# A change to a kernel

A Trainium2 kernel in Tile for eight cores. Each change is traced through the code before it is run; then its result is given, and at the end why.

## The inputs

From the reference program:

~~~python
D_MODEL = 2048
BATCH = 1
SEQ = 256
DEPTH = 1
GRID_W = 64
MEM_LEN = 256
Q_BLOCK = 128
ROPE_THETA = 10000.0
A_HEADS = 8
A_KV_HEADS = 2
A_GROUP = A_HEADS // A_KV_HEADS
A_HEAD_DIM = 128
A_WIDTH = A_HEADS * A_HEAD_DIM
B_HEADS = 8
B_Q_RANK = 512
B_KV_RANK = 512
B_NOPE = 128
B_ROPE = 64
B_V = 128
B_WIDTH = B_HEADS * B_V
MIX_WIDTH = A_WIDTH + B_WIDTH
COLS_QA = A_HEADS * A_HEAD_DIM
COLS_KA = A_KV_HEADS * A_HEAD_DIM
COLS_VA = A_KV_HEADS * A_HEAD_DIM
COLS_CQ = B_Q_RANK
COLS_CKV = B_KV_RANK
COLS_KR = B_ROPE
IN_COLS = COLS_QA + COLS_KA + COLS_VA + COLS_CQ + COLS_CKV + COLS_KR
SPLITS = (COLS_QA,
          COLS_QA + COLS_KA,
          COLS_QA + COLS_KA + COLS_VA,
          COLS_QA + COLS_KA + COLS_VA + COLS_CQ,
          COLS_QA + COLS_KA + COLS_VA + COLS_CQ + COLS_CKV)
MEM_HEADS = 4
MEM_HEAD_DIM = 128
MEM_WIDTH = MEM_HEADS * MEM_HEAD_DIM
D_FF = 4 * D_MODEL
ALPHA = (2.0 * DEPTH) ** 0.25
BETA = (8.0 * DEPTH) ** -0.25
LN_EPS = 1e-5
def setup_float32(seed: int = 0) -> dict:
    key = jax.random.key(0)
    ks = jax.random.split(key, 24)
    f32 = jnp.float32
    def w(k, fan_in, fan_out, scale=1.0):
        return jax.random.normal(k, (DEPTH, fan_in, fan_out), f32) * (fan_in ** -0.5) * scale
    def gain(k, n):
        return 1.0 + 0.02 * jax.random.normal(k, (DEPTH, n), f32)
    def bias(k, n):
        return 0.02 * jax.random.normal(k, (DEPTH, n), f32)
    return {
        "x": jax.random.normal(ks[0], (BATCH, SEQ, D_MODEL), f32),
        "mem": jax.random.normal(ks[1], (BATCH, MEM_LEN, D_MODEL), f32),
        "w_in": w(ks[2], D_MODEL, IN_COLS),
        "g_qa": gain(ks[3], A_HEAD_DIM),
        "g_ka": gain(ks[4], A_HEAD_DIM),
        "g_cq": gain(ks[5], B_Q_RANK),
        "w_uq": w(ks[6], B_Q_RANK, B_HEADS * (B_NOPE + B_ROPE)),
        "g_ckv": gain(ks[7], B_KV_RANK),
        "w_ukv": w(ks[8], B_KV_RANK, B_HEADS * (B_NOPE + B_V)),
        "w_out": w(ks[9], MIX_WIDTH, D_MODEL, BETA),
        "ln1_g": gain(ks[10], D_MODEL),
        "ln1_b": bias(ks[11], D_MODEL),
        "mem_ln_g": gain(ks[12], D_MODEL),
        "mem_ln_b": bias(ks[13], D_MODEL),
        "w_q_mem": w(ks[14], D_MODEL, MEM_WIDTH),
        "w_kv_mem": w(ks[15], D_MODEL, 2 * MEM_WIDTH),
        "w_o_mem": w(ks[16], MEM_WIDTH, D_MODEL, BETA),
        "ln2_g": gain(ks[17], D_MODEL),
        "ln2_b": bias(ks[18], D_MODEL),
        "w_mlp_in": w(ks[19], D_MODEL, D_FF, BETA),
        "w_mlp_out": w(ks[20], D_FF, D_MODEL, BETA),
        "ln3_g": gain(ks[21], D_MODEL),
        "ln3_b": bias(ks[22], D_MODEL),
    }
def setup_float32(seed=0):
    import zlib
    import numpy as np
    out = dict(_drawn_inputs(seed))
    spreads = {}
    factors = {'g_qa': 8.0,
     'g_ka': 8.0,
     'g_cq': 8.0,
     'g_ckv': 8.0,
     'ln1_g': 2.848,
     'ln1_b': 2.895,
     'mem_ln_g': 8.0,
     'mem_ln_b': 26.151,
     'ln2_g': 7.607,
     'ln2_b': 7.651,
     'ln3_g': 7.657,
     'ln3_b': 7.822}
    for name, (base, spread) in spreads.items():
        noise = np.random.default_rng([zlib.crc32(name.encode()), seed]).standard_normal(out[name].shape)
        drawn = base * np.exp(spread * noise) if base else spread * noise
        out[name] = __import__('jax').numpy.asarray(drawn.astype(out[name].dtype))
    for name, factor in factors.items():
        out[name] = (out[name] * factor).astype(out[name].dtype)
    return out
def setup_inputs():
    return {k: jnp.asarray(v).astype(jnp.bfloat16) for k, v in setup_float32(0).items()}
~~~

## The kernel

This version passes the check below.

~~~python
import math
from contextlib import ExitStack
import numpy as np
from concourse import mybir, bass
BF = mybir.dt.bfloat16
F32 = mybir.dt.float32
FR = mybir.dt.float32r
F16 = mybir.dt.float16
A = mybir.AluOpType
AF = mybir.ActivationFunctionType
AX = mybir.AxisListType
ALPHA = 2.0 ** 0.25
def input_shard_spec():
    r = ("core_a", "core_b", "hbm")
    return {
        "mem": (None, r, None),
        "w_uq": (None, None, r),
        "w_ukv": (None, None, r),
        "w_kv_mem": (None, None, r),
        "w_mlp_in": (None, None, r),
        "w_mlp_out": (None, r, None),
    }
def _consts():
    def table(rot, fn, signed):
        q = rot // 4
        f = (10000.0 ** (-np.arange(q, dtype=np.float32) / q)).astype(np.float32)
        t = np.zeros((rot, 64), np.float32)
        t[:rot // 2, :4] = np.repeat(fn(np.arange(4, dtype=np.float32)[None] * f[:, None]), 2, 0)
        col = np.arange(64, dtype=np.float32).reshape(2, 2, 16).transpose(1, 0, 2).reshape(64)
        t[rot // 2:] = np.repeat(fn(col[None] * f[:, None]), 2, 0)
        if signed:
            t[0::2] *= -1
        return t
    trig = np.concatenate([table(128, np.cos, False), table(128, np.sin, True),
                           np.concatenate([table(64, np.cos, False), table(64, np.sin, True)], 0)], 1)
    p = np.arange(128)
    ident = np.eye(128)
    perm = (p[:, None] == (p[None, :] ^ 1)) * 1.0
    dup = ((p[:, None] % 64) == (p[None, :] % 64)) * 1.0
    blk = ((p[:, None] % 32) == (p[None, :] % 32)) * (1.0 / 2048)
    m = np.arange(32)
    sel = [((p[:, None] % 16) == (m[None, :] % 16)) * ((m[None, :] // 16) == t) for t in range(2)]
    order = ((p[None, :] % 64 // 16) * 32 + p[None, :] // 64 * 16 + p[None, :] % 16 == p[:, None]) * 1.0
    return trig.astype(np.float32), np.concatenate([ident, perm, dup, blk] + sel + [order], 1)
def kernel(tc, ins, outs):
    nc = tc.nc
    G = [list(range(8))]
    out = outs[0][0]
    import ml_dtypes
    trig_np, cf_np = _consts()
    selj_np = (np.arange(4)[:, None] == np.arange(128)[None] // 32).astype(ml_dtypes.bfloat16)
    selj_d = nc.inline_tensor(selj_np, name="selj_c")
    m = np.arange(32)
    own_np = np.stack([np.concatenate([(np.arange(128)[:, None] == 32 * (c % 4) + m[None]) * (a == c // 4) for a in range(2)], 1) for c in range(8)]).astype(ml_dtypes.bfloat16)
    grp_np = np.repeat(np.arange(8)[:, None] // 4 == np.arange(2), 128, 0).astype(ml_dtypes.bfloat16)
    own_d = nc.inline_tensor(np.concatenate([own_np.reshape(1024, 64), grp_np], 1), name="own_c")
    trig_d = nc.inline_tensor(trig_np, name="trig_c")
    cf_d = nc.inline_tensor(cf_np.astype(ml_dtypes.bfloat16), name="cf_c")
    v, s, g, pe = nc.vector, nc.scalar, nc.gpsimd, nc.tensor
    nc.scalar.preload_act_table_set("natural_log_exp_and_others")
    with tc.manual_schedule(), tc.tile_pool(name="sb", bufs=1) as P, tc.tile_pool(name="ps", bufs=8, space=bass.MemoryType.PSUM) as PS:
        def T(shape, dt, name, tag=None, bufs=None):
            kw = {}
            if tag:
                kw["tag"] = tag
            if bufs:
                kw["bufs"] = bufs
            return P.tile(shape, dt, name=name, **kw)
        def psum(shape, dt, name):
            return PS.tile(shape, dt, name=name, tag="b")
        dma = nc.sync.dma_start
        pending = []
        def gate(inst):
            pending[:] = [inst]
        def load(dst, src):
            i = dma(dst, src)
            if pending:
                tc.add_manual_dep(i.ins, pending[0].ins.name, mybir.DependencyInfo(mybir.DependencyClass.Sync, mybir.DependencyReason.DATA), reason="send first")
                pending.clear()
            return i
        def kview(src):
            return src.rearrange("(k p) c -> p k c", p=128)
        def xload(q):
            load(x_sb[:, :, q * 512:(q + 1) * 512], ins["x"][0, :, q * 512:(q + 1) * 512].rearrange("(t p) c -> p t c", p=128))
        cT = T([128, 8, 256], FR, "cT", "G8", 2)
        mT = T([128, 8, 512], F16, "mT", "G8", 2)
        kvT = T([128, 8, 256], F16, "kvT")
        recv = [T([128, 2048], F16, f"recv{t}", f"rc{t}") for t in range(2)]
        early = T([128, 8192], FR, "early", "w1", 1)
        kvp = early[0:64, 0:2048].rearrange("p (r f) -> p r f", r=8)
        psel = early[0:64, 2048:3072].rearrange("p (b i d) -> p b i d", b=2, i=4)
        ex = ExitStack()
        cc = ex.enter_context(tc.collective(replica_groups=G, shared_outs=[cT[:], mT[:], kvT[:], recv[0][:], recv[1][:], kvp], sems=7))
        def send(cc, i, dst, src, after=None, **pat):
            cc.remote_dma_broadcast_einops(dst, src, remote_sem=cc.sems[i], **pat)
            if after is not None:
                tc.add_manual_dep(cc.last_trigger.ins, after.ins.name, mybir.DependencyInfo(mybir.DependencyClass.Sync, mybir.DependencyReason.DATA), reason="turn")
            cc.wait_inc(cc.sems[i], 16, acquire=[dst])
        AG = dict(repeat="R p f -> S p R f")
        A2A = dict(rearrange="R (S p) f -> S (R p) f")
        x_sb = T([128, 2, 2048], BF, "x_sb", "L8", 6)
        xload(0)
        cf = T([128, 704], BF, "cf")
        load(cf[:], cf_d[:])
        for q in range(1, 4):
            xload(q)
        idb, selb, order = cf[:, 0:128], cf[:, 512:576], cf[:, 576:704]
        pid = nc.sync.partition_id()
        xT = T([128, 16, 256], BF, "xT", "L8", 6)
        win1 = T([128, 2, 16, 128], BF, "win1", "L8", 6)
        wkvp = T([128, 16, 64], BF, "wkvp")
        def wslice(dst, off, n):
            load(dst, kview(ins["w_in"][0, :, bass.ds(off, n)]))
        for kh in range(2):
            load(win1[:, 0, 8 * kh:8 * kh + 8], kview(ins["w_in"][0, 1024 * kh:1024 * kh + 1024, bass.ds(pid * 128 + 1536, 128)]))
        selj = T([4, 128], BF, "selj")
        load(selj[:], selj_d[:])
        vecs = {}
        LNV = ["mem_ln", "ln1", "ln2", "ln3"]
        def load_vec(i):
            vecs[i] = T([4, 2, 512], BF, f"vecs{i}", "vecs", 3)
            for e, sfx in enumerate("gb"):
                load(vecs[i][:, e, :], ins[LNV[i] + "_" + sfx][0].rearrange("(j f) -> j f", j=4))
        load_vec(0)
        load_vec(1)
        gv = T([128, 8], BF, "gv")
        gv2 = T([128, 2], BF, "gv2")
        with nc.allow_non_contiguous_dma("small vectors"):
            load(gv[:, 0:4], ins["g_cq"][0].rearrange("(k p) -> p k", p=128))
            load(gv[:, 4:8], ins["g_ckv"][0].rearrange("(k p) -> p k", p=128))
        wkr = T([128, 16, 128], BF, "wkr", "kr4")
        load(wkr[:, :, 0:64], kview(ins["w_in"][0, :, 2560:2624]))
        wuq_b = T([128, 4, 256], BF, "wuq_b")
        load(wuq_b[:, :, 0:192], kview(ins["w_uq"][0]))
        wukv_b = T([128, 4, 256], BF, "wukv_b")
        load(wukv_b[:], kview(ins["w_ukv"][0]))
        trs = T([128, 192], F32, "trs")
        load(trs[:], trig_d[:])
        wz = T([128, 512], BF, "wz")
        g.memset(wz[:], 0.0)
        onesf = T([128, 128], F32, "onesf")
        g.memset(onesf[:], 1.0)
        ones = T([128, 128], FR, "ones")
        g.tensor_copy(ones[:], onesf[:])
        eps = T([128, 4], F32, "eps")
        g.memset(eps[:, 0:1], 1e-6)
        g.memset(eps[:, 1:2], 1e-5)
        g.memset(eps[:, 2:3], -0.5 * math.log(128.0))
        g.memset(eps[:, 3:4], -0.5 * math.log(192.0))
        def warm(n):
            pw = psum([128, 512], F32, "pw")
            for _ in range(n):
                pe.matmul(pw[:], lhsT=wz[:, 0:128], rhs=wz[:], start=True, stop=True)
        mats = T([128, 512], F32, "mats")
        g.tensor_copy(mats[:], cf[:, 0:512])
        idf, permf, dupf, blkf = [mats[:, 128 * i:128 * i + 128] for i in range(4)]
        idr = T([128, 128], FR, "idr")
        g.tensor_copy(idr[:], idf)
        permr = T([128, 128], FR, "permr")
        g.tensor_copy(permr[:], permf)
        idh = T([128, 128], F16, "idh")
        g.tensor_copy(idh[:], idb)
        selh = T([128, 64], F16, "selh")
        g.tensor_copy(selh[:], selb)
        ida = T([128, 128], FR, "ida")
        g.tensor_scalar(ida[:], idb, ALPHA, None, A.mult)
        warm(8)
        for kb in range(4):
            pt = psum([128, 4, 256], BF, "pt_x")
            for k4 in range(4):
                k = kb * 4 + k4
                for t in range(2):
                    pe.transpose(pt[:, k4].rearrange("p (t a c) -> p a t c", t=2, a=2)[:, t], x_sb[:, t, k * 128:(k + 1) * 128], order)
            v.tensor_copy(xT[:, kb * 4:kb * 4 + 2], pt[:, 0:2])
            s.activation(xT[:, kb * 4 + 2:kb * 4 + 4], pt[:, 2:4], AF.Copy)
        warm(5)
        def projT(w, name):
            p = psum([128, 256], F32, name)
            for k in range(16):
                pe.matmul(p[:], lhsT=w[:, k, :], rhs=xT[:, k, :], start=(k == 0), stop=(k == 15))
            return p
        pc = projT(win1[:, 0], "pc")
        c_own = T([128, 256], FR, "c_own")
        c_done = v.tensor_copy(c_own[:], pc[:])
        send(cc, 0, cT[:], c_own[:], **AG)
        for e in range(2):
            g.tensor_copy(wuq_b[:, :, 192 + e:256:2], wuq_b[:, :, 129 - e:192:2])
        trig = T([128, 3, 2, 4, 32], F32, "trig")
        def expand(i, p0, p1, rows):
            src = trs[p0:p1, 64 * i:64 * i + 64]
            for t in range(2):
                if rows:
                    r_ = src[:, 0:4].rearrange("p (r o) -> p r o", o=1).to_broadcast([p1 - p0, 4, 32])
                else:
                    r_ = src[:, 32 * t:32 * t + 32].rearrange("p (o c) -> p o c", o=1).to_broadcast([p1 - p0, 4, 32])
                g.tensor_copy(trig[p0:p1, i, t], r_)
        for q in range(4):
            expand(2, 32 * q, 32 * q + 32, q % 2 == 0)
        for i in range(2):
            expand(i, 0, 64, True)
            expand(i, 64, 128, False)
        cosa, sina, csb = [trig[:, i].rearrange("p t r c -> p (t r c)") for i in range(3)]
        def bcast_ln(i):
            t_ = T([128, 2, 512], BF, f"lnv{i}", "lnv", 3)
            for e in range(2):
                pb = psum([128, 512], F32, "pb")
                pe.matmul(pb[:], lhsT=selj[:], rhs=vecs[i][:, e, :], start=True, stop=True)
                s.activation(t_[:, e], pb[:], AF.Copy)
            return t_
        lnm = bcast_ln(0)
        for e in range(2):
            v.tensor_copy(wkr[:, :, 64 + e:128:2], wkr[:, :, 1 - e:64:2])
        gvf = T([128, 8], F32, "gvf")
        v.tensor_copy(gvf[:], gv[:])
        wuq, wukv = [early[:, 3072 + 1024 * i:4096 + 1024 * i].rearrange("p (k c) -> p k c", k=4) for i in range(2)]
        for k in range(4):
            s.activation(wukv[:, k], wukv_b[:, k], AF.Copy, scale=gvf[:, 4 + k:5 + k])
            v.tensor_scalar(wuq[:, k], wuq_b[:, k], gvf[:, k:k + 1], None, A.mult)
        gate(c_done)
        own = T([128, 66], BF, "own")
        load(own[:], own_d[bass.ds(pid * 128, 128), :])
        with nc.allow_non_contiguous_dma("small vectors"):
            load(gv2[:, 0:1], ins["g_qa"][0].rearrange("(p o) -> p o", o=1))
            load(gv2[:, 1:2], ins["g_ka"][0].rearrange("(p o) -> p o", o=1))
        mem_l = T([128, 512], BF, "mem_l")
        for j in range(4):
            load(mem_l[32 * j:32 * j + 32, :], ins["mem"][0, :, j * 512:(j + 1) * 512])
        wslice(wkvp[:], pid * 64 + 1024, 64)
        wslice(win1[:, 1], pid * 128, 128)
        wout = T([128, 2, 2048], BF, "wout")
        def load_wout(i):
            load(wout[:, i], ins["w_out"][0, bass.ds(pid * 128 + 1024 * i, 128), :])
        load_wout(1)
        load_vec(2)
        gvq = T([128, 2], F32, "gvq")
        g.tensor_copy(gvq[:], gv2[:])
        grpm = T([128, 2], F32, "grpm")
        g.tensor_copy(grpm[:], own[:, 64:66])
        for b in range(2):
            g.tensor_copy(psel[:, b].rearrange("p i d -> p (i d)"), wz[0:64, :])
        for i in range(4):
            g.tensor_scalar(psel[:, :, i, 64 * (i % 2):64 * (i % 2) + 64], mats[0:64, 0:256].rearrange("p (b d) -> p b d", b=2)[:, :, 0:64], grpm[0:64, i // 2:i // 2 + 1], None, A.mult)
        lms = T([128, 2], F32, "lms")
        def rstd(dst, src, n, ec, scale=None):
            s.activation(dst, src, AF.Ln, bias=eps[:, ec:ec + 1], scale=1.0 / n)
            s.activation(dst, dst, AF.Exp, scale=-0.5, bias=0.0 if scale is None else eps[:, scale:scale + 1])
        warm(4)
        pkr = projT(wkr, "pkr")
        ln1 = bcast_ln(1)
        def layernorm(y, gb, dst, nm):
            st = T([128, 2, 2], F32, nm + "st")
            jk = T([128, 256], F32, "junk", "lnn", 2)
            for h in range(2):
                v.tensor_reduce(st[:, h, 0:1], y[h], AX.X, A.add)
                s.activation(jk[:], y[1 - h], AF.Square, accum_out=st[:, 1 - h, 1:2])
            pm = psum([128, 2, 2], F32, nm + "pm")
            pe.matmul(pm[:].rearrange("p h c -> p (h c)"), lhsT=blkf, rhs=st[:].rearrange("p h c -> p (h c)"), start=True, stop=True)
            ms = T([128, 2], F32, nm + "ms")
            v.tensor_reduce(ms[:], pm[:].rearrange("p h c -> p c h"), AX.X, A.add)
            nv = T([128, 1], F32, nm + "nv")
            v.scalar_tensor_tensor(nv[:], ms[:, 0:1], ms[:, 0:1], ms[:, 1:2], A.mult, A.subtract)
            r = T([128, 1], F32, nm + "r")
            s.activation(r[:], nv[:], AF.Ln, bias=eps[:, 1:2], scale=-1.0)
            s.activation(r[:], r[:], AF.Exp, scale=-0.5)
            ns = []
            for h in range(2):
                n = T([128, 256], F32, nm + "n", "lnn", 2)
                v.scalar_tensor_tensor(n[:], y[h], ms[:, 0:1], gb[:, 0, 256 * h:256 * h + 256], A.subtract, A.mult)
                ns.append(n)
            for h in range(2):
                n = ns[h]
                v.scalar_tensor_tensor(dst[h], n[:], r[:], gb[:, 1, 256 * h:256 * h + 256], A.mult, A.add)
        def transpose4(src, dsts, ident, strided=False):
            cols = src[:, :].rearrange("p (f m) -> p m f" if strided else "p (m f) -> p m f", m=4)
            done = []
            for h in range(2):
                pt = psum([128, 2, 128], src.dtype, "pt4")
                for m in range(2):
                    pe.transpose(pt[:, m], cols[:, 2 * h + m], ident)
                if h == 1:
                    done.append(v.tensor_copy(dsts[h], pt[:]))
                else:
                    done.append(s.activation(dsts[h], pt[:], AF.Copy))
            return done
        sqc = [T([128, 4, 256], FR, f"sqc{i}", f"pa{i}") for i in range(2)]
        s.activation(sqc[1][:], cT[:, 4:8], AF.Square)
        v.tensor_tensor(sqc[0][:], cT[:, 0:4], cT[:, 0:4], A.mult)
        krc = T([128, 256], F32, "krc", "c1", 1)
        v.tensor_tensor(krc[:], pkr[:], csb, A.mult)
        def up(w, c0, base, name):
            p = psum([128, 256], F32, name)
            for k in range(4):
                pe.matmul(p[:], lhsT=w[:, k, c0:c0 + 128], rhs=cT[:, base + k, :], start=(k == 0), stop=(k == 3))
            return p
        pkn = up(wukv, 0, 4, "pkn")
        pqn = up(wuq, 0, 0, "pqn")
        pqr = up(wuq, 128, 0, "pqr")
        pssk = psum([128, 256], F32, "pssk")
        for k in range(4):
            pe.matmul(pssk[:], lhsT=ones[:], rhs=sqc[1][:, k, :], start=(k == 0), stop=(k == 3))
        pkd = psum([128, 256], F32, "pkd")
        pe.matmul(pkd[:], lhsT=dupf, rhs=krc[:], start=True, stop=True)
        pssq = psum([128, 4], F32, "pssq")
        for t in range(2):
            for k in range(4):
                pe.matmul(pssq[:, 2 * t:2 * t + 2], lhsT=sqc[0][:, k, t * 128:(t + 1) * 128], rhs=ones[:, 0:2], start=(k == 0), stop=(k == 3))
        rkB = T([128, 256], F32, "rkB")
        rstd(rkB[:], pssk[:], 512.0, 0)
        krd = T([128, 256], FR, "krd")
        s.activation(krd[:], pkd[:], AF.Copy)
        qn = T([128, 256], FR, "qn", "qn", 1)
        v.tensor_copy(qn[:], pqn[:])
        qr = T([128, 256], FR, "qr")
        v.tensor_tensor(qr[:], pqr[:], csb, A.mult)
        kn = T([128, 256], FR, "kn", "kn", 1)
        v.tensor_tensor(kn[:], pkn[:], rkB[:], A.mult)
        rqB = T([128, 4], F32, "rqB")
        rstd(rqB[:], pssq[:], 512.0, 0, 3)
        plm = psum([128, 2], F32, "plm")
        lmu = T([128, 2], F32, "lmu")
        lmv = T([128, 1], F32, "lmv")
        vT = T([128, 256], F16, "vT")
        jkm = T([128, 512], F32, "junkm", "yy", 1)
        pkvp = psum([64, 256], F32, "pkvp")
        def proj_kv(ks):
            for k in ks:
                pe.matmul(pkvp[:], lhsT=wkvp[:, k, :], rhs=xT[:, k, :], start=(k == 0), stop=(k == 15))
        proj_kv(range(8))
        scB = psum([128, 2, 256], F32, "scB")
        for t in range(2):
            pe.matmul(scB[:, t], lhsT=qn[:, t * 128:(t + 1) * 128], rhs=kn[:], start=True, stop=False)
            pe.matmul(scB[:, t], lhsT=qr[:, t * 128:(t + 1) * 128], rhs=krd[:], start=False, stop=True)
        proj_kv(range(8, 16))
        s.activation(jkm[:], mem_l[:], AF.Copy, accum_out=lms[:, 0:1])
        s.activation(jkm[:], mem_l[:], AF.Square, accum_out=lms[:, 1:2])
        kvp_own = T([64, 256], FR, "kvp_own")
        kvp_done = s.activation(kvp_own[:], pkvp[:], AF.Copy)
        send(cc, 6, kvp, kvp_own[:], **AG)
        gate(kvp_done)
        load_wout(0)
        load_vec(3)
        wkm = T([128, 16, 128], BF, "wkm", "kr4")
        load(wkm[:].rearrange("p (j m) c -> p j m c", j=4), ins["w_kv_mem"][0].rearrange("(j p m) c -> p j m c", j=4, m=4))
        wqm = [T([128, 8, 512], BF, f"wqm{h}", "L8", 6) for h in range(2)]
        def load_wqm(h, q):
            r0 = 1024 * h + 512 * q
            load(wqm[h][:, 4 * q:4 * q + 4], kview(ins["w_q_mem"][0, r0:r0 + 512]))
        load_wqm(0, 0)
        load_wqm(0, 1)
        pvb = up(wukv, 128, 4, "pvb")
        pe.matmul(plm[:], lhsT=blkf, rhs=lms[:], start=True, stop=True)
        def softmax(sc, rq, nm, extra=None):
            mx = T([128, 2], F32, nm + "mx")
            v.tensor_reduce(mx[:], sc[:], AX.X, A.max)
            nb = T([128, 2], F32, nm + "nb")
            v.scalar_tensor_tensor(nb[:], mx[:], -1.0, rq[:, 0:4:2], A.mult, A.mult)
            if extra is not None:
                extra()
            e = T([128, 2, 256], F16, nm + "e")
            sm = T([128, 2], F32, nm + "sm")
            for t in range(2):
                s.activation(e[:, t], sc[:, t], AF.Exp, bias=nb[:, t:t + 1], scale=rq[:, 2 * t:2 * t + 1], accum_out=sm[:, t:t + 1])
            return e, sm
        def normalise(e, sm, nm):
            rs = T([128, 2], F32, nm + "rs")
            dg = T([128, 2, 128], F16, nm + "dg")
            for t in range(2):
                v.reciprocal(rs[:, t:t + 1], sm[:, t:t + 1])
                v.tensor_scalar(dg[:, t], idh[:], rs[:, t:t + 1], None, A.mult)
            return e, dg
        held = {}
        def attend(pr, vt, oT, nm, late=False):
            e, dg = pr
            ptp = psum([128, 2, 256], F32, nm + "ptp")
            for t in range(2):
                for sb in range(2):
                    pe.matmul(ptp[:, sb, t * 128:(t + 1) * 128], lhsT=e[:, t, sb * 128:(sb + 1) * 128], rhs=dg[:, t], start=True, stop=True)
            pT = T([128, 2, 256], F16, nm + "pT", "smt", 1)
            v.tensor_copy(pT[:], ptp[:])
            held[nm] = (pT, vt, oT)
            if not late:
                attend_out(nm)
        def attend_out(nm):
            pT, vt, oT = held[nm]
            po = psum([128, 256], F32, nm + "po")
            for sb in range(2):
                pe.matmul(po[:], lhsT=vt[:, sb, :], rhs=pT[:, sb, :], start=(sb == 0), stop=(sb == 1))
            s.activation(oT, po[:], AF.Copy)
        def scale_v():
            v.tensor_tensor(vT[:], pvb[:], rkB[:], A.mult)
        eB, smB = softmax(scB, rqB, "B", scale_v)
        prB = normalise(eB, smB, "B")
        pvt = psum([128, 2, 128], F16, "pvt")
        for t in range(2):
            pe.transpose(pvt[:, t], vT[:, t * 128:(t + 1) * 128], idh[:])
        vB = T([128, 2, 128], F16, "vB")
        s.activation(vB[:], pvt[:], AF.Copy)
        pgs = psum([128, 2], F32, "pgs")
        pe.matmul(pgs[:], lhsT=permf, rhs=gvq[:], start=True, stop=True)
        gvs = T([128, 2], F32, "gvs")
        v.tensor_copy(gvs[:], pgs[:])
        pq = projT(win1[:, 1], "pq")
        s.activation(lmu[:], plm[:], AF.Copy)
        g.tensor_tensor(lmv[:], lmu[:, 0:1], lmu[:, 0:1], A.mult)
        g.tensor_tensor(lmv[:], lmu[:, 1:2], lmv[:], A.subtract)
        lmr = T([128, 1], F32, "lmr")
        s.activation(lmr[:], lmv[:], AF.Ln, bias=eps[:, 1:2])
        s.activation(lmr[:], lmr[:], AF.Exp, scale=-0.5)
        lmb = T([128, 1], F32, "lmb")
        g.tensor_scalar(lmb[:], lmu[:, 0:1], lmr[:], -1.0, A.mult, A.mult)
        mn = T([128, 512], F32, "mn", "yy", 1)
        s.activation(mn[:], mem_l[:], AF.Identity, scale=lmr[:], bias=lmb[:])
        g.tensor_tensor(mn[:], mn[:], lnm[:, 0], A.mult)
        g.tensor_tensor(mn[:], mn[:], lnm[:, 1], A.add)
        oT = T([128, 2, 256], F16, "oT")
        def turned(p, gains, col, tab, name):
            a = T([128, 256], F32, name)
            v.scalar_tensor_tensor(a[:], p[:], gains[:, col:col + 1], tab, A.mult, A.mult)
            return a
        def squared(p, name):
            sq = T([128, 256], FR, name + "_sq")
            s.activation(sq[:], p[:], AF.Square)
            return sq
        qraw = T([128, 256], FR, "qraw", "qn", 1)
        s.activation(qraw[:], pq[:], AF.Copy)
        qsq = squared(pq, "qa")
        def pick(b, base, name):
            p = psum([128, 256], F32, name)
            for i in range(4):
                pe.matmul(p[:], lhsT=psel[:, b, i], rhs=kvp[:, base + i], start=(i == 0), stop=(i == 3))
            return p
        q1 = turned(pq, gvq, 0, cosa, "q1")
        pk = pick(0, 0, "pk")
        ksq = squared(pk, "ka")
        ksw = pick(1, 0, "ksw")
        kss = psum([128, 256], F32, "kss")
        pe.matmul(kss[:], lhsT=ones[:], rhs=ksq[:], start=True, stop=True)
        qsw = psum([128, 256], F32, "qsw")
        pe.matmul(qsw[:], lhsT=permr[:], rhs=qraw[:], start=True, stop=True)
        qss = psum([128, 256], F32, "qss")
        for t in range(2):
            pe.matmul(qss[:, 2 * t:2 * t + 2], lhsT=qsq[:, t * 128:(t + 1) * 128], rhs=ones[:, 0:2], start=True, stop=True)
        pvT = pick(0, 4, "pvT")
        k1 = turned(pk, gvq, 1, cosa, "k1")
        k2 = turned(ksw, gvs, 1, sina, "k2")
        g.tensor_tensor(k1[:], k1[:], k2[:], A.add)
        q2 = turned(qsw, gvs, 0, sina, "q2")
        rk = T([128, 256], F32, "rkA", "qn2", 1)
        rstd(rk[:], kss[:], 128.0, 0)
        qA = T([128, 256], FR, "qA")
        v.tensor_tensor(qA[:], q1[:], q2[:], A.add)
        kA = T([128, 256], FR, "kA", "kn", 1)
        v.tensor_tensor(kA[:], k1[:], rk[:], A.mult)
        rqA = T([128, 4], F32, "rqA")
        rstd(rqA[:], qss[:, 0:4], 128.0, 0, 2)
        vTA = T([128, 256], F16, "vTA")
        s.activation(vTA[:], pvT[:], AF.Copy)
        mT_own = T([128, 4, 128], F16, "mT_own", "xto", 1)
        transpose4(mn, [mT_own[:, 0:2], mT_own[:, 2:4]], idf, strided=True)
        send(cc, 1, mT[:], mT_own[:].rearrange("p a b -> p (a b)"), **AG)
        pvA = psum([128, 2, 128], F16, "pvA")
        for t in range(2):
            pe.transpose(pvA[:, t], vTA[:, t * 128:(t + 1) * 128], idh[:])
        px = psum([128, 512], F32, "px")
        for t in range(2):
            for j in range(4):
                pe.matmul(px[32 * j:32 * j + 32, :], lhsT=own[:, 32 * t:32 * t + 32], rhs=x_sb[:, t, j * 512:(j + 1) * 512], start=(t == 0), stop=(t == 1))
        x_l = T([128, 512], FR, "x_l")
        s.activation(x_l[:], px[:], AF.Copy)
        scA = []
        for t in range(2):
            scA.append(psum([128, 256], F32, "scA"))
            pe.matmul(scA[t][:], lhsT=qA[:, t * 128:(t + 1) * 128], rhs=kA[:], start=True, stop=True)
        mxA, nbA, smA, rsA = [[T([128, 1], F32, f"{n}{t}") for t in range(2)] for n in ("mxA", "nbA", "smA", "rsA")]
        dgA = [T([128, 128], F16, f"dgA{t}") for t in range(2)]
        eA = [T([128, 256], F16, f"eA{t}") for t in range(2)]
        for t in range(2):
            v.tensor_reduce(mxA[t][:], scA[t][:], AX.X, A.max)
            v.scalar_tensor_tensor(nbA[t][:], mxA[t][:], -1.0, rqA[:, 2 * t:2 * t + 1], A.mult, A.mult)
            s.activation(eA[t][:], scA[t][:], AF.Exp, bias=nbA[t][:], scale=rqA[:, 2 * t:2 * t + 1], accum_out=smA[t][:])
        for t in range(2):
            v.reciprocal(rsA[t][:], smA[t][:])
            v.tensor_scalar(dgA[t][:], idh[:], rsA[t][:], None, A.mult)
        vA = T([128, 2, 128], F16, "vA")
        s.activation(vA[:], pvA[:], AF.Copy)
        attend(prB, vB, oT[:, 1], "B")
        pTA = []
        for t in range(2):
            ptp = psum([128, 2, 128], F32, "ptpA")
            for sb in range(2):
                pe.matmul(ptp[:, sb], lhsT=eA[t][:, sb * 128:(sb + 1) * 128], rhs=dgA[t][:], start=True, stop=True)
            pTA.append(T([128, 2, 128], F16, f"pTA{t}"))
            v.tensor_copy(pTA[t][:], ptp[:])
        ppB = []
        for j in range(4):
            ppB.append(psum([128, 512], F32, "ppB"))
            pe.matmul(ppB[j][:], lhsT=oT[:, 1, 0:128], rhs=wout[:, 1, j * 512:(j + 1) * 512], start=True, stop=False)
        for t in range(2):
            po = psum([128, 128], F32, "poA")
            for sb in range(2):
                pe.matmul(po[:], lhsT=vA[:, sb, :], rhs=pTA[t][:, sb, :], start=(sb == 0), stop=(sb == 1))
            s.activation(oT[:, 0, t * 128:(t + 1) * 128], po[:], AF.Copy)
        def residual(res, name):
            ps = []
            for h in range(2):
                pr_ = psum([128, 256], F32, name)
                pe.matmul(pr_[:], lhsT=ida[:], rhs=res[:, 256 * h:256 * h + 256], start=True, stop=False)
                ps.append(pr_)
            return ps
        def evac(i, dst, src):
            if i % 2 == 0:
                return v.tensor_copy(dst, src)
            return s.activation(dst, src, AF.Copy)
        part = [T([128, 2048], F16, f"part{t}", f"pa{t}") for t in range(2)]
        for t in range(2):
            for j in range(4):
                if t == 0:
                    pp = ppB[j]
                else:
                    pp = psum([128, 512], F32, "pp")
                    pe.matmul(pp[:], lhsT=oT[:, 1, 128:256], rhs=wout[:, 1, j * 512:(j + 1) * 512], start=True, stop=False)
                pe.matmul(pp[:], lhsT=oT[:, 0, t * 128:(t + 1) * 128], rhs=wout[:, 0, j * 512:(j + 1) * 512], start=False, stop=True)
                ev = evac(j, part[t][:, j * 512:(j + 1) * 512], pp[:])
                if t == 0 and j == 3:
                    send(cc, 2, recv[0][:], part[0][:], **A2A)
                if t == 1 and j % 2 == 1:
                    send(cc, 3 + j // 2, recv[1][:, (j - 1) * 512:(j + 1) * 512], part[1][:, (j - 1) * 512:(j + 1) * 512], **A2A)
        gate(ev)
        load_wqm(1, 0)
        load_wqm(1, 1)
        y1 = residual(x_l[:], "y1")
        pkv = psum([128, 256], F32, "pkv")
        mTv = mT[:].rearrange("p r (m j i) -> p m j r i", m=4, j=4)
        for k in range(16):
            pe.matmul(pkv[:], lhsT=wkm[:, k, :], rhs=mTv[:, k % 4, k // 4], start=(k == 0), stop=(k == 15))
        kv_own = T([128, 256], F16, "kv_own")
        kv_done = s.activation(kv_own[:], pkv[:], AF.Copy)
        send(cc, 5, kvT[:], kv_own[:], **AG)
        def reduce_scatter(pr_, recv, sel, pieces):
            for t, js in pieces:
                for h in range(2):
                    for j in js:
                        pe.matmul(pr_[h][32 * j:32 * j + 32, :], lhsT=sel[:, 32 * t:32 * t + 32], rhs=recv[t](j)[:, 256 * h:256 * h + 256], start=False, stop=(t == 1))
        reduce_scatter(y1, [lambda j, r=r: r[:, j * 512:(j + 1) * 512] for r in recv], selh, [(0, range(4)), (1, range(2)), (1, range(2, 4))])
        x1 = T([128, 512], FR, "x1")
        layernorm([y1[0][:], y1[1][:]], ln1, [x1[:, 0:256], x1[:, 256:512]], "l1")
        x1T = T([128, 4, 128], F16, "x1T")
        transpose4(x1, [x1T[:, 0:2], x1T[:, 2:4]], idr[:])
        ln2 = bcast_ln(2)
        ex.close()
        x2Tt = T([128, 2, 8, 256], BF, "x2T", "G8", 2)
        x2T = [x2Tt[:, h] for h in range(2)]
        fin = T([128, 2, 8, 256], BF, "fin", "G8", 2)
        rb0 = T([128, 2048], BF, "recvb0", "rc0")
        rb1 = T([128, 2048], BF, "recvb1", "rc1")
        cc = ex.enter_context(tc.collective(replica_groups=G, shared_outs=[x2Tt[:], fin[:], rb0[:], rb1[:]], sems=8))
        gate(kv_done)
        wom = []
        for h in range(2):
            w = T([128, 2, 2048], BF, f"wom{h}", "L8", 6)
            load(w[:], kview(ins["w_o_mem"][0, 256 * h:256 * h + 256]))
            wom.append(w)
        w1 = T([128, 16, 1024], BF, "w1", "w1", 1)
        w1v = w1[:].rearrange("p (j m) c -> p j m c", j=4)
        w1s = ins["w_mlp_in"][0].rearrange("(j m p) c -> p j m c", j=4, m=4)
        def load_w1(m):
            load(w1v[:, :, m], w1s[:, :, m])
        load_w1(0)
        load_w1(1)
        pqm = psum([128, 4, 32], F32, "pqm")
        pe.matmul(pqm[:].rearrange("p h i -> p (h i)"), lhsT=wz[:, 0:128], rhs=wz[:, 0:128], start=True, stop=False)
        for mh in range(2):
            for h in range(4):
                for j in range(4):
                    for m in (2 * mh, 2 * mh + 1):
                        k = 4 * j + m
                        pe.matmul(pqm[:, h], lhsT=wqm[k // 8][:, k % 8, h * 128:(h + 1) * 128], rhs=x1T[:, m, 32 * j:32 * j + 32], start=False, stop=(mh == 1 and h == 3 and j == 3 and m == 3))
        qm = T([128, 4, 32], F16, "qm")
        v.tensor_copy(qm[:], pqm[:])
        psc = psum([128, 256], F32, "psc")
        for h in range(4):
            pe.matmul(psc[32 * h:32 * h + 32, :], lhsT=qm[:, h, :], rhs=kvT[:, h, :], start=True, stop=True)
        vm = T([128, 2, 512], F16, "vm")
        pvm = psum([128, 2, 512], F16, "pvm")
        for h in range(4):
            for mb in range(2):
                pe.transpose(pvm[:, mb, h * 128:(h + 1) * 128], kvT[:, 4 + h, mb * 128:(mb + 1) * 128], idh[:])
        warm(2)
        y2 = residual(x1[:], "y2")
        mx = T([128, 1], F32, "mmx")
        v.tensor_reduce(mx[:], psc[:], AX.X, A.max)
        v.tensor_scalar(mx[:], mx[:], -(128.0 ** -0.5), None, A.mult)
        em = T([128, 256], F16, "em")
        sm = T([128, 1], F32, "msm")
        s.activation(em[:], psc[:], AF.Exp, bias=mx[:], scale=128.0 ** -0.5, accum_out=sm[:])
        s.activation(vm[:], pvm[:], AF.Copy)
        v.reciprocal(sm[:], sm[:])
        mdg = T([128, 128], F16, "mdg")
        v.tensor_scalar(mdg[:], idh[:], sm[:], None, A.mult)
        ppm = psum([128, 2, 128], F32, "ppm")
        for mb in range(2):
            pe.matmul(ppm[:, mb], lhsT=em[:, mb * 128:(mb + 1) * 128], rhs=mdg[:], start=True, stop=True)
        pmT = T([128, 2, 128], F16, "pmT")
        v.tensor_copy(pmT[:], ppm[:])
        warm(1)
        pom = psum([128, 4, 32], F32, "pom")
        for h in range(4):
            for mb in range(2):
                pe.matmul(pom[:, h], lhsT=vm[:, mb, h * 128:(h + 1) * 128], rhs=pmT[:, mb, 32 * h:32 * h + 32], start=(mb == 0), stop=(mb == 1))
        warm(1)
        om = T([128, 4, 32], F16, "om")
        v.tensor_copy(om[:], pom[:])
        for h in range(4):
            for e in range(2):
                for j in range(4):
                    pe.matmul(y2[e][32 * j:32 * j + 32, :], lhsT=om[:, h, :], rhs=wom[h // 2][:, h % 2, j * 512 + 256 * e:j * 512 + 256 * e + 256], start=False, stop=(h == 3))
        warm(2)
        x2 = T([128, 512], FR, "x2")
        layernorm([y2[0][:], y2[1][:]], ln2, [x2[:, 0:256], x2[:, 256:512]], "l2")
        x2o = [T([128, 2, 128], BF, f"x2o{h}") for h in range(2)]
        x2_done = transpose4(x2, [x2o[0][:], x2o[1][:]], idr[:])[1]
        for h in range(2):
            send(cc, h, x2T[h], x2o[h][:].rearrange("p a b -> p (a b)"), **AG)
        gate(x2_done)
        load_w1(2)
        load_w1(3)
        w2 = []
        for h in range(4):
            w = T([128, 2, 2048], BF, f"w2_{h}", "L8", 6)
            load(w[:], kview(ins["w_mlp_out"][0, 256 * h:256 * h + 256]))
            w2.append(w)
        hT = T([128, 8, 256], BF, "hT", "kr4")
        x2v = [x2T[h][:].rearrange("p r (m j t i) -> p m j t r i", m=2, j=4, t=2) for h in range(2)]
        phs = []
        for h in range(2):
            for f in range(8):
                if h == 0:
                    phs.append(psum([128, 256], F32, "ph"))
                ph = phs[f]
                for m in range(2):
                    for j in range(4):
                        pe.matmul(ph[:].rearrange("p (t c) -> p t c", t=2), lhsT=w1v[:, j, 2 * h + m, f * 128:(f + 1) * 128], rhs=x2v[h][:, m, j], start=(h == m == j == 0), stop=(h == m == 1 and j == 3))
                if h == 1:
                    rl = T([128, 256], F32, "rl", "rl", 2)
                    s.activation(rl[:], ph[:], AF.Relu)
                    v.tensor_tensor(hT[:, f], rl[:], rl[:], A.mult)
        part2 = [T([128, 2048], BF, f"partb{t}", f"pa{t}") for t in range(2)]
        ln3 = bcast_ln(3)
        for t in range(2):
            for j in range(4):
                pp = psum([128, 512], F32, "pp2")
                for f in range(8):
                    pe.matmul(pp[:], lhsT=hT[:, f, t * 128:(t + 1) * 128], rhs=w2[f // 2][:, f % 2, j * 512:(j + 1) * 512], start=(f == 0), stop=(f == 7))
                if t == 1 and j == 3:
                    v.tensor_copy(part2[t][:, 1536:1792], pp[:, 0:256])
                    s.activation(part2[t][:, 1792:2048], pp[:, 256:512], AF.Copy)
                else:
                    evac(j, part2[t][:, j * 512:(j + 1) * 512], pp[:])
                if t == 0 and j == 3:
                    send(cc, 2, rb0[:], part2[0][:], **A2A)
                if t == 1 and j > 0:
                    lo, hi = (0 if j == 1 else j * 512), j * 512 + 512
                    send(cc, 2 + j, rb1[:, lo:hi], part2[1][:, lo:hi], **A2A)
        y3 = residual(x2[:], "y3")
        warm(2)
        reduce_scatter(y3, [lambda j: rb0[:, j * 512:(j + 1) * 512], lambda j: rb1[:, j * 512:(j + 1) * 512]], selb, [(0, range(4)), (1, range(3)), (1, [3])])
        x3 = [T([128, 256], BF, f"x3_{h}") for h in range(2)]
        layernorm([y3[0][:], y3[1][:]], ln3, [x3[0][:], x3[1][:]], "l3")
        for h in range(2):
            send(cc, 6 + h, fin[:, h], x3[h][:], **AG)
        ex.close()
        ov = out.rearrange("(r q) (j h f) -> h j q r f", r=8, j=4, h=2)
        for h in range(2):
            for j in range(4):
                eng = nc.sync if j % 2 == 0 else nc.scalar
                eng.dma_start(ov[h, j], fin[32 * j:32 * j + 32, h])
~~~

## The check

Each version is built for the chip and then run in the instruction-level simulator with its race detector on. The run must end, and the outputs must be finite and agree with the reference within bounds. A version can fail by a data race, a semaphore race, a deadlock, NaN or inf, wrong values, a read of memory that it has not written, or a refusal by the build. The simulator fills memory that was never written with NaN and refuses most reads of bytes that still belong to an earlier tile. Tile gives a tile its slot at its first write; tiles of one tag take their slots in the order in which the code first writes them, while other ready work may be reordered; a deadlock over slots is found when the kernel is built.

## Change 1, to the kernel above

~~~diff
--- before.py
+++ after.py
@@ -98,6 +98,23 @@
             cc.wait_inc(cc.sems[i], 16, acquire=[dst])
         AG = dict(repeat="R p f -> S p R f")
         A2A = dict(rearrange="R (S p) f -> S (R p) f")
+        selj = T([4, 128], BF, "selj")
+        nc.scalar.dma_start(selj[:], selj_d[:])
+        gv = T([128, 8], BF, "gv")
+        gv2 = T([128, 2], BF, "gv2")
+        with nc.allow_non_contiguous_dma("small vectors"):
+            for k, nm in enumerate(("g_cq", "g_ckv")):
+                nc.scalar.dma_start(gv[:, 4 * k:4 * k + 4], ins[nm][0].rearrange("(k p) -> p k", p=128))
+            for k, nm in enumerate(("g_qa", "g_ka")):
+                nc.scalar.dma_start(gv2[:, k:k + 1], ins[nm][0].rearrange("(p o) -> p o", o=1))
+        vecs = {}
+        LNV = ["mem_ln", "ln1", "ln2", "ln3"]
+        def load_vec(i, eng):
+            vecs[i] = T([4, 2, 512], BF, f"vecs{i}", "vecs", 3)
+            for e, sfx in enumerate("gb"):
+                eng.dma_start(vecs[i][:, e, :], ins[LNV[i] + "_" + sfx][0].rearrange("(j f) -> j f", j=4))
+        for i in range(3):
+            load_vec(i, nc.scalar)
         x_sb = T([128, 2, 2048], BF, "x_sb", "L8", 6)
         xload(0)
         cf = T([128, 704], BF, "cf")
@@ -113,21 +130,6 @@
             load(dst, kview(ins["w_in"][0, :, bass.ds(off, n)]))
         for kh in range(2):
             load(win1[:, 0, 8 * kh:8 * kh + 8], kview(ins["w_in"][0, 1024 * kh:1024 * kh + 1024, bass.ds(pid * 128 + 1536, 128)]))
-        selj = T([4, 128], BF, "selj")
-        load(selj[:], selj_d[:])
-        vecs = {}
-        LNV = ["mem_ln", "ln1", "ln2", "ln3"]
-        def load_vec(i):
-            vecs[i] = T([4, 2, 512], BF, f"vecs{i}", "vecs", 3)
-            for e, sfx in enumerate("gb"):
-                load(vecs[i][:, e, :], ins[LNV[i] + "_" + sfx][0].rearrange("(j f) -> j f", j=4))
-        load_vec(0)
-        load_vec(1)
-        gv = T([128, 8], BF, "gv")
-        gv2 = T([128, 2], BF, "gv2")
-        with nc.allow_non_contiguous_dma("small vectors"):
-            load(gv[:, 0:4], ins["g_cq"][0].rearrange("(k p) -> p k", p=128))
-            load(gv[:, 4:8], ins["g_ckv"][0].rearrange("(k p) -> p k", p=128))
         wkr = T([128, 16, 128], BF, "wkr", "kr4")
         load(wkr[:, :, 0:64], kview(ins["w_in"][0, :, 2560:2624]))
         wuq_b = T([128, 4, 256], BF, "wuq_b")
@@ -219,9 +221,6 @@
         gate(c_done)
         own = T([128, 66], BF, "own")
         load(own[:], own_d[bass.ds(pid * 128, 128), :])
-        with nc.allow_non_contiguous_dma("small vectors"):
-            load(gv2[:, 0:1], ins["g_qa"][0].rearrange("(p o) -> p o", o=1))
-            load(gv2[:, 1:2], ins["g_ka"][0].rearrange("(p o) -> p o", o=1))
         mem_l = T([128, 512], BF, "mem_l")
         for j in range(4):
             load(mem_l[32 * j:32 * j + 32, :], ins["mem"][0, :, j * 512:(j + 1) * 512])
@@ -231,7 +230,6 @@
         def load_wout(i):
             load(wout[:, i], ins["w_out"][0, bass.ds(pid * 128 + 1024 * i, 128), :])
         load_wout(1)
-        load_vec(2)
         gvq = T([128, 2], F32, "gvq")
         g.tensor_copy(gvq[:], gv2[:])
         grpm = T([128, 2], F32, "grpm")
@@ -330,15 +328,19 @@
         for t in range(2):
             pe.matmul(scB[:, t], lhsT=qn[:, t * 128:(t + 1) * 128], rhs=kn[:], start=True, stop=False)
             pe.matmul(scB[:, t], lhsT=qr[:, t * 128:(t + 1) * 128], rhs=krd[:], start=False, stop=True)
-        proj_kv(range(8, 16))
         s.activation(jkm[:], mem_l[:], AF.Copy, accum_out=lms[:, 0:1])
         s.activation(jkm[:], mem_l[:], AF.Square, accum_out=lms[:, 1:2])
+        pe.matmul(plm[:], lhsT=blkf, rhs=lms[:], start=True, stop=True)
+        s.activation(lmu[:], plm[:], AF.Copy)
+        g.tensor_tensor(lmv[:], lmu[:, 0:1], lmu[:, 0:1], A.mult)
+        g.tensor_tensor(lmv[:], lmu[:, 1:2], lmv[:], A.subtract)
+        proj_kv(range(8, 16))
         kvp_own = T([64, 256], FR, "kvp_own")
         kvp_done = s.activation(kvp_own[:], pkvp[:], AF.Copy)
         send(cc, 6, kvp, kvp_own[:], **AG)
         gate(kvp_done)
         load_wout(0)
-        load_vec(3)
+        load_vec(3, nc.sync)
         wkm = T([128, 16, 128], BF, "wkm", "kr4")
         load(wkm[:].rearrange("p (j m) c -> p j m c", j=4), ins["w_kv_mem"][0].rearrange("(j p m) c -> p j m c", j=4, m=4))
         wqm = [T([128, 8, 512], BF, f"wqm{h}", "L8", 6) for h in range(2)]
@@ -348,7 +350,6 @@
         load_wqm(0, 0)
         load_wqm(0, 1)
         pvb = up(wukv, 128, 4, "pvb")
-        pe.matmul(plm[:], lhsT=blkf, rhs=lms[:], start=True, stop=True)
         def softmax(sc, rq, nm, extra=None):
             mx = T([128, 2], F32, nm + "mx")
             v.tensor_reduce(mx[:], sc[:], AX.X, A.max)
@@ -368,8 +369,7 @@
                 v.reciprocal(rs[:, t:t + 1], sm[:, t:t + 1])
                 v.tensor_scalar(dg[:, t], idh[:], rs[:, t:t + 1], None, A.mult)
             return e, dg
-        held = {}
-        def attend(pr, vt, oT, nm, late=False):
+        def attend_p(pr, nm):
             e, dg = pr
             ptp = psum([128, 2, 256], F32, nm + "ptp")
             for t in range(2):
@@ -377,11 +377,8 @@
                     pe.matmul(ptp[:, sb, t * 128:(t + 1) * 128], lhsT=e[:, t, sb * 128:(sb + 1) * 128], rhs=dg[:, t], start=True, stop=True)
             pT = T([128, 2, 256], F16, nm + "pT", "smt", 1)
             v.tensor_copy(pT[:], ptp[:])
-            held[nm] = (pT, vt, oT)
-            if not late:
-                attend_out(nm)
-        def attend_out(nm):
-            pT, vt, oT = held[nm]
+            return pT
+        def attend_o(pT, vt, oT, nm):
             po = psum([128, 256], F32, nm + "po")
             for sb in range(2):
                 pe.matmul(po[:], lhsT=vt[:, sb, :], rhs=pT[:, sb, :], start=(sb == 0), stop=(sb == 1))
@@ -389,20 +386,6 @@
         def scale_v():
             v.tensor_tensor(vT[:], pvb[:], rkB[:], A.mult)
         eB, smB = softmax(scB, rqB, "B", scale_v)
-        prB = normalise(eB, smB, "B")
-        pvt = psum([128, 2, 128], F16, "pvt")
-        for t in range(2):
-            pe.transpose(pvt[:, t], vT[:, t * 128:(t + 1) * 128], idh[:])
-        vB = T([128, 2, 128], F16, "vB")
-        s.activation(vB[:], pvt[:], AF.Copy)
-        pgs = psum([128, 2], F32, "pgs")
-        pe.matmul(pgs[:], lhsT=permf, rhs=gvq[:], start=True, stop=True)
-        gvs = T([128, 2], F32, "gvs")
-        v.tensor_copy(gvs[:], pgs[:])
-        pq = projT(win1[:, 1], "pq")
-        s.activation(lmu[:], plm[:], AF.Copy)
-        g.tensor_tensor(lmv[:], lmu[:, 0:1], lmu[:, 0:1], A.mult)
-        g.tensor_tensor(lmv[:], lmu[:, 1:2], lmv[:], A.subtract)
         lmr = T([128, 1], F32, "lmr")
         s.activation(lmr[:], lmv[:], AF.Ln, bias=eps[:, 1:2])
         s.activation(lmr[:], lmr[:], AF.Exp, scale=-0.5)
@@ -412,6 +395,17 @@
         s.activation(mn[:], mem_l[:], AF.Identity, scale=lmr[:], bias=lmb[:])
         g.tensor_tensor(mn[:], mn[:], lnm[:, 0], A.mult)
         g.tensor_tensor(mn[:], mn[:], lnm[:, 1], A.add)
+        prB = normalise(eB, smB, "B")
+        pvt = psum([128, 2, 128], F16, "pvt")
+        for t in range(2):
+            pe.transpose(pvt[:, t], vT[:, t * 128:(t + 1) * 128], idh[:])
+        vB = T([128, 2, 128], F16, "vB")
+        pgs = psum([128, 2], F32, "pgs")
+        pe.matmul(pgs[:], lhsT=permf, rhs=gvq[:], start=True, stop=True)
+        gvs = T([128, 2], F32, "gvs")
+        v.tensor_copy(gvs[:], pgs[:])
+        pq = projT(win1[:, 1], "pq")
+        pp_b = attend_p(prB, "B")
         oT = T([128, 2, 256], F16, "oT")
         def turned(p, gains, col, tab, name):
             a = T([128, 256], F32, name)
@@ -423,7 +417,7 @@
             return sq
         qraw = T([128, 256], FR, "qraw", "qn", 1)
         s.activation(qraw[:], pq[:], AF.Copy)
-        qsq = squared(pq, "qa")
+        qsq = squared(qraw, "qa")
         def pick(b, base, name):
             p = psum([128, 256], F32, name)
             for i in range(4):
@@ -443,7 +437,7 @@
         pvT = pick(0, 4, "pvT")
         k1 = turned(pk, gvq, 1, cosa, "k1")
         k2 = turned(ksw, gvs, 1, sina, "k2")
-        g.tensor_tensor(k1[:], k1[:], k2[:], A.add)
+        v.tensor_tensor(k1[:], k1[:], k2[:], A.add)
         q2 = turned(qsw, gvs, 0, sina, "q2")
         rk = T([128, 256], F32, "rkA", "qn2", 1)
         rstd(rk[:], kss[:], 128.0, 0)
@@ -455,12 +449,14 @@
         rstd(rqA[:], qss[:, 0:4], 128.0, 0, 2)
         vTA = T([128, 256], F16, "vTA")
         s.activation(vTA[:], pvT[:], AF.Copy)
+        s.activation(vB[:], pvt[:], AF.Copy)
         mT_own = T([128, 4, 128], F16, "mT_own", "xto", 1)
         transpose4(mn, [mT_own[:, 0:2], mT_own[:, 2:4]], idf, strided=True)
         send(cc, 1, mT[:], mT_own[:].rearrange("p a b -> p (a b)"), **AG)
         pvA = psum([128, 2, 128], F16, "pvA")
         for t in range(2):
             pe.transpose(pvA[:, t], vTA[:, t * 128:(t + 1) * 128], idh[:])
+        attend_o(pp_b, vB, oT[:, 1], "B")
         px = psum([128, 512], F32, "px")
         for t in range(2):
             for j in range(4):
@@ -483,7 +479,7 @@
             v.tensor_scalar(dgA[t][:], idh[:], rsA[t][:], None, A.mult)
         vA = T([128, 2, 128], F16, "vA")
         s.activation(vA[:], pvA[:], AF.Copy)
-        attend(prB, vB, oT[:, 1], "B")
+        warm(6)
         pTA = []
         for t in range(2):
             ptp = psum([128, 2, 128], F32, "ptpA")
~~~

### Trace

1. Hunks in order.
 - `selj`, `gv`, `gv2`, `vecs0..2` are now loaded at the top through `nc.scalar.dma_start`; tag "vecs", 3 slots.
 - The old loads of these tiles on the sync queue go, in three hunks.
 - The `plm` matmul, `lmu` copy and two `lmv` ops move before `proj_kv(range(8, 16))`; one PSUM tile of tag "b" is first written earlier.
 - `load_vec(3, nc.sync)` bypasses `load`.
 - `attend` is split into `attend_p` (after `pq`) and `attend_o` (after `pvA`).
 - The memory layernorm moves before `normalise`.
 - The `vB` copy moves from right after `pvt` to after `vTA`.
 - `qsq` squares `qraw`, not `pq`. The `k1` add moves from gpsimd to vector. `warm(6)` replaces the `attend` call.

2. Early loads. `selj` [4,128], `gv` in two [128,4] pieces, `gv2` in two [128,1] columns and `vecs{i}` [4,2,512] keep the sources and shapes of the removed lines. Column order: `gv[:, 4 * k:...]` puts g_cq in 0:4 and g_ckv in 4:8; `gv2` puts g_qa in 0 and g_ka in 1. Both match the uses `gvf[:, 4 + k:5 + k]` and `gvq[:, 1:2]` through `turned(pk, gvq, 1, ...)`. The transposing patterns stay under `allow_non_contiguous_dma`. A DMA issued from ACT is HWDGE, and no cast occurs (BF to BF), so the issuer is legal.

3. Are the readers ordered after data on a different queue? `gvf`, `gvq` and the `bcast_ln` matmuls read these tiles by name, so tile dependencies put a wait on each load. All writers precede all readers in the code.

4. Tag "vecs". vecs0, 1, 2 take three slots. vecs3 needs one back: vecs0 is last read by the two `pb` matmuls of `bcast_ln(0)`, long before `load_vec(3, nc.sync)`. Those matmuls need only `selj` and vecs0, on the ACT queue. vecs2 stays until `bcast_ln(2)`, vecs1 until `bcast_ln(1)`; neither is needed by vecs3. No cycle.

5. `pending`. `gate(c_done)` is consumed by the `own` load; `gate(kvp_done)` by `load_wout(0)`, ahead of vecs3. Bypassing `load` therefore leaves no stale gate.

6. Moved `plm`. It is written between the two halves of the `pkvp` accumulation. Could its start clear the has_written bits of `pkvp`? `plm` and `pkvp` are two live tiles of a PSUM pool, one bank each, and the Trainium skill's PSUM page confines the clearing to the 2 KiB bank and written quadrants. `proj_kv(range(8, 16))` goes on adding to k=0..7.

7. Order around it. PE waits at `plm` for `lms`, from two ACT copies of `mem_l`. ACT instructions ahead of those (`rkB`, `krd`, `rqB`) read pssk, pkd, pssq, all issued earlier on PE. `mem_l` waits for `own`'s gate at most, that is `c_done`. ACT then waits at `lmu` for `plm`, already ahead of the second `proj_kv`. gpsimd reads `lmu` in SBUF, not PSUM. No cycle.

8. Layernorm of mem. `jkm` and `mn` share tag "yy" with one slot; `jkm` ends at the Square, and `mn` is first written later on the same engine. `lmv` is written before `lmr` reads it; `lnm` comes from `bcast_ln(0)`. `mn` is read by `transpose4` later. Bytes and names are in place.

9. PSUM slots with the late `vB` copy. First writes from `pvt` on: pvt, pgs, pq, Bptp, pk, ksw, kss, qsw, qss, pvT. Is there a cycle with eight slots? Going by code order, pgs is released by `gvs`, pq by `qraw` and `q1` (`qsq` no longer reads it), Bptp by the `pT` copy, all before pk is written. At pvT the tiles with readers still to come are pvt, pk, ksw, kss, qsw, qss, pvT: seven of eight. Then `k1`, `k2`, `q2`, the rstds, `vTA` and `vB` free them all before the pt4 tiles.

10. A strict rotation would differ: qss is the eighth after pvt, would reuse its bank, and its readers in `rstd(rqA[:], ...)` precede the `vB` copy on ACT, which would be a cycle. The tile scheduler takes slots from a free pool, so pgs, pq and Bptp banks can serve instead. Of the places that the change touches, this is the narrowest.

11. Later banks. pt4 twice, pvA, Bpo, px, scA0, scA1, pw: pvA waits for the `vA` copy, scA for the max and Exp ops; at most about five are open. `warm(6)` writes its own tile with start=True, with no reader, and `wz` was zeroed early. Then ptpA twice, four ppB and poA: ptpA is released by its copy and scA is done, so six or fewer stay open.

12. `attend` split. `attend_p` needs `eB` and `dg` from vector, both before `gvs` in code. `pT` has tag "smt", one slot and one user. On PE, Bptp sits after `pq`; on vector, the `pT` copy precedes `q1`, and neither needs a later PE result. `attend_o` reads `vB`, written after `vTA`; the ACT chain to there waits on pk, kss, qss and pvT, all before `attend_o` on PE. `oT[:, 1]` is filled before `ppB` reads `oT[:, 1, 0:128]`. `transpose4(mn, ...)` ahead of it waits on gpsimd only for `mn`, whose inputs are done.

13. `qsq`. `qraw` is a float32r copy of pq, in SBUF, written just before on ACT; the tile dependency supplies the wait. Tag "qn" has one slot: `qn` was last read by the `scB` matmuls. Squaring the copy changes the norm by rounding at most.

14. `k1` add on vector: k1 and k2 are F32 SBUF tiles starting at partition 0, written just before on vector; Tile orders a same-engine read after write. `kA` reads k1 after it. No two-quadrant input arises.

15. Removed names: `held` and `late` have no remaining user, and the sole `attend` call is gone; `load_vec` has no one-argument call left. The send order 0, 6, 1, 2.. is unchanged, with the same semaphores and targets.

16. Weighing. No fault is found. The riskiest access is `s.activation(vB[:], pvt[:], AF.Copy)` so late, holding a bank through pvT; the count of seven live tiles out of a free pool of eight closes it. If anything fails, a slot deadlock there is likeliest. The forecast is a pass.

Verdict before the run: it passes the check (chance of passing: 77 in 100).

### Result

The version passed the check.

## Why change 1 passed

A near version read memory that it had not written, or went out of bounds:

~~~text
concourse.bass_interp.WorkerFailure: Worker process crashed during simulation: 1 (exit code 1), 2 (exit code 1), 3 (exit code 1), 4 (exit code 1), 5 (exit code 1), 6 (exit code 1), 7 (exit code 1), 8 (exit code 1)
Worker 1 raised RuntimeError: Attempt to read data for sbuf tensor lms_313 (id: 46) accessed memory that's uninitialized
(The other workers' errors are in this exception's `raised`, and on stderr.)
~~~

From that version to this one:

~~~diff
--- before.py
+++ after.py
@@ -329,7 +329,7 @@
             pe.matmul(scB[:, t], lhsT=qn[:, t * 128:(t + 1) * 128], rhs=kn[:], start=True, stop=False)
             pe.matmul(scB[:, t], lhsT=qr[:, t * 128:(t + 1) * 128], rhs=krd[:], start=False, stop=True)
-        pe.matmul(plm[:], lhsT=blkf, rhs=lms[:], start=True, stop=True)
         s.activation(jkm[:], mem_l[:], AF.Copy, accum_out=lms[:, 0:1])
         s.activation(jkm[:], mem_l[:], AF.Square, accum_out=lms[:, 1:2])
+        pe.matmul(plm[:], lhsT=blkf, rhs=lms[:], start=True, stop=True)
         s.activation(lmu[:], plm[:], AF.Copy)
         g.tensor_tensor(lmv[:], lmu[:, 0:1], lmu[:, 0:1], A.mult)
~~~

The new memory statistics could most easily break at `lms`. It is declared by `lms = T([128, 2], F32, "lms")` with no memset, and only two instructions write it: the Copy with `accum_out=lms[:, 0:1]` and the Square with `accum_out=lms[:, 1:2]`. The change moves its reader, `pe.matmul(plm[:], lhsT=blkf, rhs=lms[:], ...)`, up from after `pvb`, but leaves it behind both writers. Tile therefore sees a write and then a read, and makes PE wait for ACT.

The near version differs only in placing that matmul above the two activations. Tile then has no earlier write to wait for, so the matmul reads unwritten bytes. Its message names tensor `lms_313` and "uninitialized", and all eight workers crashed; only worker 1's error is printed. The deciding rule, that dependencies follow the order of accesses in the code, is how Tile tracks a read after a write, and it agrees with both runs. In the earlier passing kernel the matmul also stood after both activations.

The rest of the chain keeps that order: `lmu` copies `plm`, the two `lmv` operations follow, and `lmr` reads `lmv` last. The matmul between the halves of `pkvp` does not disturb that sum, because the two live PSUM tiles do not share a bank.

On a chip. No chip run of this version is shown, and a pass in the simulator leaves that open.

The trace in hindsight. Step 7 decided it ("PE waits at `plm` for `lms`"), though it did not say that the wait exists only because both writes stand earlier; step 16 put the risk at `vB` instead. Step 7 says "two ACT copies": one is a Square. Step 4 says the `pb` matmuls "need only `selj` and vecs0": each also needs a free PSUM bank of the eight. Step 12 says "`eB` and `dg` from vector": `eB` is written by `s.activation`, on ACT; only `dg` is from vector. Step 9's recount holds: `pvt`, `pk`, `ksw`, `kss`, `qsw`, `qss`, `pvT`, seven of eight. Step 10's rotation doubt is settled for this build: no slot deadlock arose.

To carry over. When a matmul that reads accumulator outputs is moved, check that every instruction writing that tile still stands before it in the code, since Tile orders a read only after writes traced earlier.
